# A change to a kernel

A Trainium2 kernel in raw Bass. Each change is traced through the code before it is run; then its result is given, and at the end why.

## The inputs

From the reference program:

~~~python
D_MODEL = 2048
BATCH = 1
SEQ = 256
DEPTH = 2
PLE_DIM = 256
POOL_EXPAND = 2
E_POOL = POOL_EXPAND * D_MODEL
POOL_WINDOWS = (2, 4, 8, 16)
N_POOL_GROUPS = len(POOL_WINDOWS)
G_POOL = E_POOL // N_POOL_GROUPS
N_HEADS = D_MODEL // 128
Q_RANK = 512
KV_RANK = 512
NOPE_DIM = 128
ROPE_DIM = 64
V_DIM = 128
QK_DIM = NOPE_DIM + ROPE_DIM
E_MLA = N_HEADS * V_DIM
ROPE_THETA = 10000.0
Q_BLOCK = 128
SM_SCALE = QK_DIM ** -0.5
NEG_INF = -1e30
EPS = 1e-6
N_POOL_LAYERS = (DEPTH + 1) // 2
N_MLA_LAYERS = DEPTH // 2
MLA_IN_DIM = Q_RANK + KV_RANK + ROPE_DIM + E_MLA
DEPTH_2 = 1
MEM_LEN = 256
HEAD_DIM = 64
A_WIDTH = 3 * D_MODEL // 8
A_HEADS = A_WIDTH // HEAD_DIM
A_PATTERNS = ((128, 1), (512, 4), (2048, 16))
B_WIDTH = D_MODEL // 4
B_HEADS = B_WIDTH // HEAD_DIM
BLOCK_Q = 128
C_HEADS = 4
C_VW = 3 * D_MODEL // 8
C_DV = C_VW // C_HEADS
C_DK = C_DV // 2
C_KW = C_HEADS * C_DK
C_GATE_RANK = 16
C_GATE_TAU = 16.0
C_CHUNK = 64
MIX_WIDTH = A_WIDTH + B_WIDTH + C_VW
def setup_inputs(seed=0):
    out = dict(first_inputs(seed))
    for name, value in second_inputs(seed + 1).items():
        if name != "x":
            out[name + "_2"] = value
    return out
def setup_inputs(seed=0):
    import zlib
    import numpy as np
    out = dict(_drawn_inputs(seed))
    spreads = {}
    factors = {'pool_scale': 2.949,
     'mla_q_norm': 4.87,
     'mla_kv_norm': 3.716,
     'ple_norm': 8.0,
     'mem_norm_2': 8.0,
     'f_bias_2': 64.0,
     'c_gate_b_2': 7.554,
     'c_norm_2': 5.779,
     'norm_cross_2': 8.0,
     'conv_b_2': 38.233,
     'norm_ffn_2': 8.0}
    for name, (base, spread) in spreads.items():
        noise = np.random.default_rng([zlib.crc32(name.encode()), seed]).standard_normal(out[name].shape)
        drawn = base * np.exp(spread * noise) if base else spread * noise
        out[name] = __import__('jax').numpy.asarray(drawn.astype(out[name].dtype))
    for name, factor in factors.items():
        out[name] = (out[name] * factor).astype(out[name].dtype)
    return out
~~~

## The kernel

This version passes the check below. Parts that the changes do not touch are left out, as marked.

~~~python
import math
from collections import defaultdict, namedtuple
from contextlib import ExitStack, contextmanager
import numpy as np
import concourse.bass as bass
from concourse import mybir
F32, F32R, I32 = mybir.dt.float32, mybir.dt.float32r, mybir.dt.int32
ACT = mybir.ActivationFunctionType
ALU = mybir.AluOpType
AXX = mybir.AxisListType.X
D = 2048
T = 256
KT = D // 128
NCH = D // 512
# ... lines 15 to 35 left out
MIN_W = (Q_RANK + KV_RANK + ROPE + D) // 7
ZW = 480
Z_COLS = [(c * ZW, min(ZW, Z_W - c * ZW)) for c in range(13)]
Z_ORDER = [12, 8, 9, 10, 11, 0, 1, 2, 3, 4, 5, 6, 7]
# ... lines 40 to 45 stand in the diff
           ("heads", 48, 12), ("mla_out", 32, 4), ("proj1", 4, 4), ("gate1", 32, 4), ("ckv", 16, 2), ("z", 104, 13),
           ("out2", 32, 4), ("cq", 8, 1), ("co", 8, 4), ("up", 176, 22), ("down", 96, 4)]
UNITS_END = {n: sum(u for _, u, _ in LINEARS[:k + 1]) for k, (n, _, _) in enumerate(LINEARS)}
CHUNKS_END = {n: sum(c for _, _, c in LINEARS[:k + 1]) for k, (n, _, _) in enumerate(LINEARS)}
# ... lines 50 to 53 left out
HEAD_UNITS = {c: UNITS_END["uq"] + sum(8 if kind == "gate" else 2 for kind, _ in HEAD_CHUNKS[:n + 1]) for n, c in enumerate(HEAD_CHUNKS)}
# ... lines 55 to 64 left out
def laid_out(inputs):
# ... lines 66 to 68 left out
    for _, name, row in GAINS:
        v = inputs[name] if row is None else inputs[name][row]
        columns.append(np.asarray(v).reshape(-1, 128).T)
# ... lines 72 to 74 left out
def shape_constants():
    s, t = np.arange(128)[:, None], np.arange(256)[None, :]
    ident = np.eye(128, dtype=np.float32)
# ... lines 78 to 98 left out
    for size in (128, 64, 32, 16, 8, 4, 2):
        mid = b // size * size + size // 2
        decay.append(((b >= mid) & (a >= mid) & (a <= b)) | ((b < mid) & (a > b) & (a < mid)))
        masks.append((a // size == b // size) & (b % size >= size // 2) & (a % size < size // 2))
# ... lines 103 to 106 left out
    return {"ident": ident, "edge": edge.reshape(1, 64), "causal": causal, "rel": rel, "decay": decay,
# ... lines 108 to 110 left out
class Tally:
    def __init__(self):
        self.n, self.reg, self.per = defaultdict(int), None, {}
    def at(self, name, k=0):
        v = self.n.get(name, 0) + k
        return self.reg * self.per[name] + v if self.reg is not None and self.per.get(name) else v
    def add(self, name, k=1):
        self.n[name] = self.n.get(name, 0) + k
    @contextmanager
    def loop(self, reg, turns, **per):
# ... lines 121 to 123 left out
        got = {k: v - begin.get(k, 0) for k, v in self.n.items() if v != begin.get(k, 0)}
        assert got == {k: v for k, v in per.items() if v}, f"loop counts {got}, said {per}"
        for k, v in got.items():
            self.n[k] = begin.get(k, 0) + turns * v
        self.reg, self.per = None, {}
def units_of(nkt, width=512):
    if nkt == FKT:
        return [(2 * u, 2 * u + 1) for u in range(19)] + [(k,) for k in range(38, 43)]
    per = 1024 // width if width < 256 else 2
    return [tuple(range(k, min(k + per, nkt))) for k in range(0, nkt, per)]
def build(nc, a, out):
# ... lines 135 to 137 left out
    def S(name):
        if name not in sems:
            sems[name] = ctx.enter_context(nc.semaphore(name))
        return sems[name]
    base = (nc.sbuf_base + 63) // 64 * 64
    limit = nc.sbuf_usable_end
    def at(name, off, shape, dt=F32):
        size = int(np.prod(shape[1:])) * 4
        assert base + off + size <= limit, (name, base + off + size - limit)
        return nc.alloc_sbuf_tensor_at(name, shape, dt, offset=base + off)[:]
# ... lines 148 to 156 left out
    ident = fixed("identity", [128, 128])
# ... lines 158 to 170 left out
    xh, xl = xhl[:, :, 0, :], xhl[:, :, 1, :]
# ... lines 172 to 273 left out
    ps = ctx.enter_context(nc.psum_tensor("ps", [128, 8, 512], F32))[:]
    def MM(s, tt):
        return ps[:, 2 * s + tt, :]
    def TB(b):
        return ps[:, 4 + b, :]
# ... lines 279 to 293 left out
    w_in2, w_out2 = weights(a["w_in_2"][0]), weights(a["w_out_2"][0])
# ... lines 295 to 313 left out
    def head_chunk_out(eng, kind, c):
        set_read(eng, CHUNKS_END["uq"] + HEAD_CHUNKS.index((kind, c)))
# ... lines 316 to 319 left out
    def z_chunk_out(eng, c):
        set_read(eng, CHUNKS_END["ckv"] + Z_ORDER.index(c))
    def chunk_out(eng, linear, c, of=4):
        n = CHUNKS_END[linear] - of + c
# ... lines 324 to 329 left out
    AT = {"mla": 0, "a": 16, "b": 28, "cross": 36, "end": 40}
    def heads_done(eng, before):
        eng.wait_ge(S("at_done"), AT[before] + 4)
    CROSS = Attention("cross", 4, 128, 128, 256)
    def over_heads(eng, t, parts, step, behind=0, **per_turn):
        before = None
# ... lines 336 to 351 left out
    def _(sp):
        t = Tally()
        def unit(src, kts, width):
            slot = t.n.get("unit", 0) % RAW
            sp.wait_ge(S("w_lo"), t.at("unit", 1))
            if t.reg is not None:
                sp.sem_inc(S("units_begun"), 1)
            n = len(kts) * width
            dst = raw[:, slot, 0:n].rearrange("p (k n) -> p k n", n=width)
            sp.dma_start(dst, src).then_inc(S(f"raw_full{slot}"), 16)
            t.add("unit")
        def chunk(w, nkt, col, width=512):
            for kts in units_of(nkt, width):
                unit(w[:, kts[0]:kts[-1] + 1, bass.ds(col, width)], kts, width)
# ... lines 366 to 378 left out
        for n, kts in enumerate(units_of(KT)):
            if n in X_BEFORE:
                x_piece(X_BEFORE.index(n))
# ... lines 382 to 389 left out
        with sp.Fori(0, 2) as g, t.loop(g, 2, unit=32):
# ... lines 391 to 396 left out
        def layer_end(n):
            for c in range(NCH):
# ... lines 399 to 409 left out
                chunk(w_ukv, 4, c * 512)
        columns(w_mout)
        layer_end(1)
        for c in range(2):
# ... lines 414 to 422 stand in the diff
            chunk(w_co, 4, c * 512)
        with sp.Fori(0, 10) as g, t.loop(g, 10, unit=16):
            chunk(w_up, KT, g * 512 + D_FF)
            chunk(w_up, KT, g * 512)
        chunk(w_up, KT, 5120 + D_FF, 384)
        chunk(w_up, KT, 5120, 384)
        for c in range(NCH):
# ... lines 430 to 437 left out
    def _(pe):
        t = Tally()
        pe.sem_inc(S("w_used"), RING)
        def take_bank():
            b = t.n.get("bank", 0) % 4
# ... lines 443 to 446 left out
        def to_bank(src, f0, tiles=2):
            b = take_bank()
            for k in range(tiles):
                for tt in range(2):
                    f = f0 + k * 128
                    last = pe.transpose(TB(b)[:, k * 256 + tt * 128:k * 256 + tt * 128 + 128], src[:, tt, f:f + 128], ident)
            last.then_inc(S("t_full"), 1)
        def xpose(src, nkt, ready=None):
            for g in range(nkt // 2):
# ... lines 456 to 461 left out
                if k % 2 == 0:
                    g = total - n + k // 2
                    pe.wait_ge(S(f"t_free{g % 4}"), g // 4 + 2)
            return ready
# ... lines 466 to 473 stand in the diff
                units = [units[g] for g in order]
            for kts in units:
                slot = t.n.get("unit", 0) % RING
                pe.wait_ge(S("w_lo"), t.at("unit", RAW + 1))
                for n, k in enumerate(kts):
                    if ready:
                        ready(k)
                    wh = w_hi[:, slot, n * width:(n + 1) * width]
                    wl = w_lo[:, slot, n * width:(n + 1) * width]
                    for tt in range(2):
                        tok = slice(tt * 128, tt * 128 + 128)
                        dst = MM(s, tt)[:, 0:width]
                        pe.matmul(dst, xhi[:, k, tok], wh, start=k == units[0][0], stop=False)
                        pe.matmul(dst, xhi[:, k, tok], wl, start=False, stop=False)
                        last = pe.matmul(dst, xlo[:, k, tok], wh, start=False, stop=k == units[-1][-1])
                last.then_inc(S("w_used"), 1)
                t.add("unit")
                if kts is units[-1]:
                    t.add("chunk")
                    t.add(f"set{s}")
                yield
        def feature_chunk(xs, nkt, banks, width=512, ready=None):
            s = t.n.get("chunk", 0) % 2
            pe.wait_ge(S(f"mm_free{s}"), t.at(f"set{s}", 1))
            for kts in units_of(nkt, width):
                slot = t.n.get("unit", 0) % RING
                pe.wait_ge(S("w_lo"), t.at("unit", RAW + 1))
                for n, k in enumerate(kts):
                    if ready:
                        ready(k)
                    for j in range(width // 128):
                        cols = slice(n * width + j * 128, n * width + j * 128 + 128)
# ... lines 506 to 508 left out
                        last = pe.matmul(bank[:, 0:T], w_lo[:, slot, cols], xs[:, k, 0, :],
                                         start=False, stop=k == nkt - 1, skip_group_check=True)
# ... lines 511 to 515 left out
        def feature_pairs(xhi, xlo, nkt, width=512, ready=None):
            s = t.n.get("chunk", 0) % 2
            pe.wait_ge(S(f"mm_free{s}"), t.at(f"set{s}", 1))
            for kts in units_of(nkt, width):
                slot = t.n.get("unit", 0) % RING
                pe.wait_ge(S("w_lo"), t.at("unit", RAW + 1))
                for n, k in enumerate(kts):
                    if ready:
                        ready(k)
                    for j in range(width // 128):
                        cols = slice(n * width + j * 128, n * width + j * 128 + 128)
                        wh, wl = w_hi[:, slot, cols], w_lo[:, slot, cols]
                        dst = MM(s, j // 2)[:, (j % 2) * T:(j % 2) * T + T]
                        pe.matmul(dst, wh, xhi[:, k, :], start=k == 0 and j % 2 == 0, stop=False, skip_group_check=True)
                        pe.matmul(dst, wh, xlo[:, k, :], start=False, stop=False, skip_group_check=True)
                        last = pe.matmul(dst, wl, xhi[:, k, :], start=False, stop=k == nkt - 1, skip_group_check=True)
# ... lines 532 to 536 left out
        def first_chunk(src, source_ready=None, width=512, banks_ready=None, run=chunk, early=0):
            first = t.n["bank"] - early
            ahead = 2 if early == 2 else 3
            def ready(k):
                if k % 2 == 0:
                    if early <= k // 2 + ahead < KT // 2:
                        turn(src, source_ready, k // 2 + ahead)
                    n = first + k // 2
# ... lines 545 to 549 left out
            run(xh, xl, KT, width, ready)
# ... lines 551 to 559 left out
        def linear(src, source_ready=None, banks_ready=None, early=0, last=None):
            first_chunk(src, source_ready, banks_ready=banks_ready, early=early)
            for c in range(3):
                chunk(xh, xl, KT, ready=last if c == 2 else None)
        def columns(xhi=xh, xlo=xl, nkt=KT, turns=2, ready=None, width=512):
            with pe.Fori(0, turns) as g, t.loop(g, turns, unit=2 * len(units_of(nkt)), chunk=2, set0=1, set1=1):
                for c in range(2):
                    chunk(xhi, xlo, nkt, width, ready if c == 0 else None)
        def split_ready(name, before=0):
            return lambda k: pe.wait_ge(S(name), before + k // 2 + 1) if k % 2 == 0 else None
        ready = split_ready("x_split")
# ... lines 571 to 583 left out
        def pool_group(pooled, first=False):
# ... lines 585 to 597 left out
        columns(yh, yl, 32, ready=lambda k: pe.wait_ge(S("y_lo"), Y_PIECES.index(k) + 1) if k in Y_PIECES else None)
# ... lines 599 to 620 left out
        chunk(qlh, qll, 4, ready=q_banks[0])
# ... lines 622 to 624 left out
        for _ in range(2):
# ... lines 626 to 628 left out
        for tt in range(2):
            last = pe.transpose(TB(b)[0:64, tt * 128:tt * 128 + 128], kpe[:, tt, :], ident)
        last.then_inc(S("t_full"), 1)
        for _ in range(3):
# ... lines 633 to 656 left out
        def heads_out(g):
# ... lines 658 to 663 left out
            pe.wait_ge(S("at_done"), 4 + (2 * g + 2 if g < 3 else HEADS))
# ... lines 665 to 670 left out
        out_units = chunk_units(xh, xl, KT, 512, out_ready)
        def mla_heads():
            T_BANK, S_BANK, P_BANK, O_BANK = (TB((t.n["bank"] + b) % 4) for b in range(4))
            for i in range(HEADS + 3):
# ... lines 675 to 695 left out
                if i >= 3:
                    hd = i - 3
                    pe.wait_ge(S("at_PTE"), 5 + hd)
                    pe.wait_ge(S("at_done"), 4 + hd)
# ... lines 700 to 718 left out
        for _ in out_units:
            pass
        for _ in range(NCH - 1):
# ... lines 722 to 726 left out
        def attention(parts, chunks):
            def scores(j, head):
# ... lines 729 to 731 left out
                pe.wait_ge(S("at_done"), t.at("at", j))
# ... lines 733 to 749 left out
            def step(j, head):
# ... lines 751 to 756 left out
                if head(0):
# ... lines 758 to 761 left out
                    for tt in range(2):
                        pe.transpose(B[0:at.d, tt * 128:tt * 128 + 128], q_st[:, tt, 0:at.d], ident)
                        last = pe.transpose(B[0:at.d, 256 + tt * 128:384 + tt * 128], k_st[:, tt, 0:at.d], ident)
# ... lines 765 to 771 left out
            pe.wait_ge(S("at_done"), t.at("at", 4))
        ready_ple = split_ready("p_split", 1)
        layer_end(1, ready_ple, None)
        chunk(xh, xl, KT, ready=split_ready("mem_split"))
# ... lines 776 to 778 left out
        pe.matmul(TB(b)[0:A_H, 0:384], reltab, relone, start=True, stop=True).then_inc(S("t_full"), 1)
        updated1 = lambda g: gated(pe, 1, g // 2 + 1)
        chunk(xh, xl, KT, ready=early_turns(h, updated1, 6))
        first_chunk(h, updated1, Z_COLS[12][1], early=6)
        def z_units(chunks):
            for c in chunks:
                yield from chunk_units(xh, xl, KT, Z_COLS[c][1])
        for u, _ in enumerate(z_units([8])):
            if u == 2:
                z_chunk_out(pe, 12)
                b = take_bank()
                for tt in range(2):
                    last = pe.transpose(TB(b)[0:16, tt * 128:tt * 128 + 128], z[:, tt, Z_GL:Z_GL + 16], ident)
                last.then_inc(S("t_full"), 1)
        for u, _ in enumerate(z_units([9])):
            if u == 2:
                banks_read(pe, t)
                for tt in range(2):
                    b = take_bank()
                    pe.matmul(TB(b)[:, 0:C_KW], glt[:, tt * 128:tt * 128 + 128], w2a, start=True, stop=True).then_inc(S("t_full"), 1)
        def decay_sums(lv):
            pe.wait_ge(S("gla_e"), lv)
            for hd in range(C_H):
                for tt in range(2):
                    o = TB(hd // 2)[0:C_DK, (hd % 2) * 256 + tt * 128:(hd % 2) * 256 + tt * 128 + 128]
                    last = pe.matmul(o, lgd[:, tt, hd * C_DK:hd * C_DK + C_DK], dmat[:, tt if lv == 0 else lv + 1, :], start=True, stop=True)
            last.then_inc(S("gla_d"), 1)
        def gla_products(k, q, tiles):
            for n, (ktok, qtok) in enumerate(tiles):
                for hd in range(C_H):
                    last = pe.matmul(TB(2 + n)[:, hd * 128:hd * 128 + 128], k[:, hd, ktok], q[:, hd, qtok], start=True, stop=True)
            last.then_inc(S("gla_p"), 1)
        tok0, tok1 = slice(0, 128), slice(128, 256)
        for u, _ in enumerate(z_units([10])):
            if u == 0:
                pe.wait_ge(S("log_forget"), 1)
                b = take_bank()
                pe.matmul(TB(b)[0:B_H, 0:256], lf8[:, 0, :], trio, start=True, stop=False)
                pe.matmul(TB(b)[0:B_H, 128:256], lf8[:, 1, :], trio[:, 0:128], start=False, stop=True).then_inc(S("t_full"), 1)
            if u == 1:
                z_chunk_out(pe, 9)
            if 1 <= u <= 4:
                hd = u - 1
                b = take_bank()
                for m, c0 in enumerate((Z_QC, Z_KC)):
                    for tt in range(2):
                        last = pe.transpose(TB(b)[0:C_DK, m * 256 + tt * 128:m * 256 + tt * 128 + 128],
                                            z[:, tt, c0 + hd * C_DK:c0 + hd * C_DK + C_DK], ident)
# ... lines 827 to 833 left out
        for lv in range(8):
            if lv < 7:
                decay_sums(lv + 1)
            next(z_left)
# ... lines 838 to 840 left out
            for _ in range(2):
                next(z_left)
        assert next(z_left, None) is None
        for u, _ in enumerate(z_units([2])):
            if u == 0:
# ... lines 846 to 848 left out
                for hd in range(C_H):
                    v0, v1 = (z[:, tt, Z_VC + hd * C_DV:Z_VC + (hd + 1) * C_DV] for tt in range(2))
                    pe.matmul(TB(hd)[:, 0:C_DV], gat[:, 0, hd, :], v0, start=True, stop=True)
                    pe.matmul(TB(hd)[:, C_DV:2 * C_DV], gat[:, 2, hd, :], v0, start=True, stop=False)
                    last = pe.matmul(TB(hd)[:, C_DV:2 * C_DV], gat[:, 1, hd, :], v1, start=False, stop=True)
                last.then_inc(S("gla_o"), 1)
        for _ in z_units([3]):
            pass
        def mix_source(g):
            if g < 3:
                return 256 * g
# ... lines 860 to 879 stand in the diff
        MIX_BANK = [MM((CHUNKS_END["z"] - 1) % 2, n) for n in range(2)]
        def hybrid_heads():
            T_BANK, S_BANK, P_BANK, O_BANK = (TB(b) for b in range(4))
            A0_ = AT["a"]
            out_units = None
            for i in range(HYB_HEADS + 3):
                if i >= 3:
# ... lines 887 to 889 left out
                    for n in range(3):
                        last = pe.transpose(P_BANK[:, n * 128:n * 128 + 128], HLG[hd % 3][:, n * 128:n * 128 + 128], ident)
                    last.then_inc(S("at_PT"), 1)
                if i == 0:
                    next(z_left)
                if i < HYB_HEADS:
# ... lines 896 to 902 left out
                    for tt in range(2):
                        pe.transpose(T_BANK[0:64, tt * 128:tt * 128 + 128], z[:, tt, q0:q0 + 64], ident)
                        last = pe.transpose(T_BANK[0:64, 256 + tt * 128:384 + tt * 128], z[:, tt, k0:k0 + 64], ident)
                    last.then_inc(S("at_T"), 1)
# ... lines 907 to 920 stand in the diff
                    if hd in (0, 6, A_H):
                        z_chunk_out(pe, {0: 3, 6: 4, A_H: 7}[hd])
                    pe.wait_ge(S("at_PTE"), A0_ + 5 + hd)
                    pe.wait_ge(S("at_done"), A0_ + 4 + hd)
                    for n, (q, kb) in enumerate(((0, 0), (1, 0), (1, 1))):
                        last = pe.matmul(O_BANK[:, q * 64:q * 64 + 64], HPT[hd % 2][:, n, :], z[:, kb, v0:v0 + 64], start=kb == 0, stop=kb == q)
                    last.then_inc(S("at_O"), 1)
                if 1 <= i <= HYB_HEADS:
                    hd = i - 1
                    if i == 1:
                        pe.wait_ge(S("a_padded"), 1)
# ... lines 932 to 934 left out
                    pe.wait_ge(S("at_TE"), A0_ + hd + 1)
                    pe.wait_ge(S("at_L"), A0_ + hd)
                    for q, (c0, nk) in enumerate(((0, 128), (128, 256))):
                        last = pe.matmul(S_BANK[:, c0:c0 + nk], HQK[hd % 2][:, 0, q * 128:q * 128 + 128], HQK[hd % 2][:, 1, 0:nk], start=True, stop=True)
# ... lines 939 to 951 stand in the diff
        attention([CROSS], "cq")
        xpose(cot, 4)
        ready = last_banks(2)
        for c in range(NCH):
            chunk(xh[:, 12:16], xl[:, 12:16], 4, ready=ready if c == 0 else None)
# ... lines 957 to 968 left out
        feature_chunk(xhl, KT, 1, ready=rstd_row)
        pe.wait_ge(S("ffn_row_read"), 1)
        with pe.Fori(0, 9) as g, t.loop(g, 9, unit=16, chunk=2, set0=1, set1=1):
# ... lines 972 to 978 left out
        for c in range(NCH):
            chunk(fyh, fyl, FKT, ready=None if c else y_ready)
        assert t.n["unit"] == TOTAL_UNITS and t.n["chunk"] == CHUNKS_END["down"], t.n
    @block.scalar
    def _(act):
        t = Tally()
        def hi(k):
            for _ in range(k):
                u = t.n.get("unit", 0)
                if t.reg is not None or u < TOTAL_UNITS:
                    slot = u % RAW
                    full = 16 * (u // RAW + 1)
                    act.wait_ge(S(f"raw_full{slot}"), t.reg * (t.per["unit"] * 16 // RAW) + full if t.reg is not None else full)
                    act.wait_ge(S("w_used"), t.at("unit", 1))
                    act.activation(w_hi[:, u % RING, :], raw[:, slot, :], ACT.Copy).then_inc(S("w_hi"), 1)
                t.add("unit")
        def chunk(units):
            hi(units)
            s = t.n.get("chunk", 0) % 2
            t.add("chunk")
            act.wait_ge(S("w_used"), t.at("unit", RING - LEAD))
            return s
        def skip(units):
            hi(units)
            t.add("chunk")
        def xpose_hi(dst, nkt, g0=None):
            for g in range(nkt // 2):
                act.wait_ge(S("t_full"), t.at("bank", 1))
                bank = TB(t.n["bank"] % 4)
                if g0 is None:
                    last = act.activation(dst[:, 2 * g:2 * g + 2, :], bank.rearrange("p (k n) -> p k n", n=T), ACT.Copy)
                else:
                    for k in range(2):
                        last = act.activation(dst[:, 2 * g + k, :], bank[:, k * 256:k * 256 + 256], ACT.Copy,
                                              scale=gain[:, g0 + 2 * g + k:g0 + 2 * g + k + 1])
                last.then_inc(S("x_hi"), 1)
                t.add("bank")
        def square(src, dst, scale=1.0, width=512):
            if t.n.get("junk"):
                act.wait_ge(S("junk_written"), t.at("junk"))
            act.activation(junk[:, 0:width], src, ACT.Square, scale=scale, accum_out=dst).then_inc(S("junk_written"), 1)
            t.add("junk")
        def group(g, g0=None, src=None, slot=None, features=None):
            if features is None:
                xpose_hi(xh[:, 2 * g:2 * g + 2, :], 2, None if g0 is None else g0 + 2 * g)
            else:
                split_hi(xh, features, g, g0)
# ... lines 1026 to 1074 left out
        def split_hi(dst, src, g, g0):
            for k in range(2 * g, 2 * g + 2):
                last = act.activation(dst[:, k, :], src[:, k, :], ACT.Copy, scale=gain[:, g0 + k:g0 + k + 1])
            last.then_inc(S("x_hi"), 1)
# ... lines 1079 to 1082 left out
        for g in range(KT // 2):
            if 2 * g in X_PIECES:
                act.wait_ge(S(f"x_in{X_PIECES.index(2 * g)}"), 16)
# ... lines 1086 to 1090 left out
        def lo_part_out(banks, dst=part, nt=4):
# ... lines 1092 to 1094 left out
            act.activation(dst, lo_half(banks)[:, 0:nt, :], ACT.Copy).then_inc(S("lo_part"), 1)
            t.add("part")
        def pooled_hi(g, c):
            act.wait_ge(S("pooled"), 2 * g + c + 1)
            act.activation(phl[:, 4 * c:4 * c + 4, 0, :], wsum[g % 2][:, :, PAD:], ACT.Copy).then_inc(S("pooled_hi"), 1)
# ... lines 1100 to 1102 left out
        def y_hi(n):
            k = slice(Y_PIECES[n], Y_PIECES[n + 1])
            act.activation(yh[:, k, :], y32[:, k, :], ACT.Copy).then_inc(S("y_hi"), 1)
# ... lines 1106 to 1171 left out
        def split_p(n):
            act.wait_ge(S(f"ple_in{n}"), 16)
            act.activation(ph, pfeat, ACT.Copy).then_inc(S("x_hi"), 1)
# ... lines 1175 to 1186 left out
        for tt in range(2):
# ... lines 1188 to 1191 left out
        for tt in range(2):
# ... lines 1193 to 1201 left out
        for tt in range(2):
# ... lines 1203 to 1205 left out
        for tt in range(2):
# ... lines 1207 to 1234 left out
        def q_pe_out(tt):
            for half in range(2):
                b = t.n["bank"] % 4
                act.wait_ge(S("t_full"), t.at("bank", 1))
                act.activation(qpt[:, half * 4:half * 4 + 4, tt * 128:tt * 128 + 128], TB(b).rearrange("p (m n) -> p m n", n=128),
                               ACT.Copy).then_inc(S(f"t_free{b}"), 1)
# ... lines 1241 to 1249 left out
        def mla_heads():
            T_BANK, P_BANK = (TB((t.n["bank"] + b) % 4) for b in (0, 2))
            for i in range(HEADS + 3):
                hi(min(1, STEP_UNITS[i]))
                if i >= 3:
                    hd = i - 3
                    act.wait_ge(S("at_PT"), hd + 1)
                    act.activation(MPT[hd % 2].rearrange("p k n -> p (k n)"), P_BANK[:, 0:384], ACT.Copy).then_inc(S("at_PTE"), 1)
                if i < HEADS:
                    act.wait_ge(S("at_T"), i + 1)
                    act.activation(MQK[i % 2], T_BANK.rearrange("p (m n) -> p m n", m=2), ACT.Copy).then_inc(S("at_TE"), 1)
# ... lines 1261 to 1278 left out
        def attention(parts):
            def step(j, head):
                if head(3):
                    s, (at, hd) = slot(j, 3), head(3)
                    act.wait_ge(S("at_PT"), t.at("at", j - 2))
                    act.activation(PTS[s].rearrange("p k n -> p (k n)")[:, 0:at.keys0 + 256], TB(s)[:, 0:at.keys0 + 256], ACT.Copy)\
                       .then_inc(S("at_PTE"), 1)
                if head(0):
                    s, (at, hd) = slot(j, 0), head(0)
                    act.wait_ge(S("at_T"), t.at("at", 1 + j))
                    act.activation(QK[s][0:at.d], TB(s)[0:at.d, :].rearrange("p (m n) -> p m n", m=2), ACT.Copy).then_inc(S("at_TE"), 1)
# ... lines 1290 to 1298 left out
        for c in range(NCH):
# ... lines 1300 to 1314 left out
        def z_out(s, c):
            col, width = Z_COLS[c]
            read_out(s, lambda tt: z[:, tt, col:col + width], scale=9, width=width)
# ... lines 1318 to 1337 left out
        for u in range(8):
# ... lines 1339 to 1341 left out
            if 1 <= u <= 4:
# ... lines 1343 to 1345 left out
                act.activation(gq[:, hd, :], TB(b)[0:C_DK, 0:256], ACT.Copy, scale=C_DK ** -0.5)
                act.activation(gk[:, hd, :], TB(b)[0:C_DK, 256:512], ACT.Copy).then_inc(S(f"t_free{b}"), 1)
# ... lines 1348 to 1368 left out
            if u == 4:
                act.wait_ge(S("gla_ms"), 1)
                act.activation(cst[:, 1, :], cst[:, 0, :], ACT.Sqrt).then_inc(S("gla_root"), 1)
        z_out(chunk(0), 2)
# ... lines 1373 to 1381 stand in the diff
            act.wait_ge(S("mix_ready"), 1)
            for i in range(HYB_HEADS + 3):
                hi(min(1, HYB_UNITS[i]))
                if i >= 3:
                    hd = i - 3
                    act.wait_ge(S("at_PT"), A0_ + hd + 1)
                    act.activation(HPT[hd % 2].rearrange("p k n -> p (k n)"), P_BANK[:, 0:384], ACT.Copy).then_inc(S("at_PTE"), 1)
                if i < HYB_HEADS:
                    act.wait_ge(S("at_T"), A0_ + i + 1)
                    act.activation(HQK[i % 2][0:64], T_BANK[0:64, :].rearrange("p (m n) -> p m n", m=2), ACT.Copy).then_inc(S("at_TE"), 1)
                if 2 <= i < HYB_HEADS + 2:
                    hd = i - 2
                    act.wait_ge(S("at_L"), A0_ + hd + 1)
                    for q, (c0, n) in enumerate(((0, 128), (128, 256))):
# ... lines 1396 to 1417 stand in the diff
        read_out(first_chunk(GAIN["cross"], h, 10, early=6), lambda tt: cqt[:, tt, :], scale=10)
        attention([CROSS])
        heads_done(act, "end")
        xpose_hi(xh[:, 12:16], 4)
        for c in range(NCH):
            skip(2)
# ... lines 1424 to 1431 left out
        with act.Fori(0, 9) as g, t.loop(g, 9, unit=16, chunk=2, conv=1, part=2):
# ... lines 1433 to 1442 left out
        def y_hi(n):
            k = slice(8 * n, min(8 * n + 8, FKT))
            act.wait_ge(S("y_pairs"), 2 * n + 2 if n < 4 else 11)
            act.activation(fyh[:, k, :], fy[:, k, :], ACT.Copy).then_inc(S("fy_hi"), 1)
# ... lines 1447 to 1466 left out
        for c in range(NCH):
            skip(len(units_of(FKT)) - (0 if c else 3))
            if c:
                square_out(c - 1)
        square_out(NCH - 1)
# ... lines 1472 to 1475 left out
    def _(dve):
# ... lines 1477 to 1482 left out
        dve.sem_inc(S("at_done"), 4)
# ... lines 1484 to 1488 left out
        def lo(k):
            for _ in range(k):
                u = t.n.get("unit", 0)
                if t.reg is not None or u < TOTAL_UNITS:
                    dve.wait_ge(S("w_hi"), t.at("unit", 1))
                    dve.tensor_tensor(w_lo[:, u % RING, :], raw[:, u % RAW, :], w_hi[:, u % RING, :].bitcast(F32), ALU.subtract)\
                       .then_inc(S("w_lo"), 1)
                t.add("unit")
        def chunk(units):
            lo(units)
            s = t.n.get("chunk", 0) % 2
            t.add("chunk")
            dve.wait_ge(S("w_used"), t.at("unit", RING - LEAD))
            return s
        def skip(units):
            lo(units)
            t.add("chunk")
        def xpose_lo(dst, hi_part, nkt, g0=None):
            for g in range(nkt // 2):
                dve.wait_ge(S("x_hi"), t.at("xh", 1))
                b = t.n["bank"] % 4
                if g0 is None:
                    k = slice(2 * g, 2 * g + 2)
                    last = dve.tensor_tensor(dst[:, k, :], TB(b).rearrange("p (k n) -> p k n", n=T), hi_part[:, k, :].bitcast(F32),
                                             ALU.subtract)
                else:
                    for k in range(2):
                        c = g0 + 2 * g + k
                        last = dve.scalar_tensor_tensor(dst[:, 2 * g + k, :], TB(b)[:, k * 256:k * 256 + 256], gain[:, c:c + 1],
# ... lines 1518 to 1521 left out
        def group(g, g0=None, features=None, sem=None):
# ... lines 1523 to 1525 left out
            else:
                split_lo(xl, xh, features, g, g0, sem)
# ... lines 1528 to 1547 left out
        def mean(slot, width, cols=NCH):
            link(dve.reduce_sum(ms[:, slot, :], sums[:, slot, :, 0:cols], AXX))
            dve.tensor_scalar(ms[:, slot, :], ms[:, slot, :], 1.0 / width, EPS, ALU.mult, ALU.add).then_inc(S("mean_square"), 1)
# ... lines 1551 to 1554 left out
        def norm(slot, width=D):
# ... lines 1556 to 1558 left out
        def split_lo(dst, hi_part, src, g, g0, sem):
            dve.wait_ge(S("x_hi"), t.at("xh", 1))
# ... lines 1561 to 1580 left out
        for tt in range(2):
# ... lines 1582 to 1605 left out
        def mean_of_window(g):
# ... lines 1607 to 1611 left out
            dve.scalar_tensor_tensor(sw[:, :, PAD:], sw[:, :, PAD:], 1.0 / w, uw[:, :, PAD:], ALU.mult, ALU.subtract).then_inc(S("pooled"), 1)
# ... lines 1613 to 1642 left out
        def y_lo(n):
            k = slice(Y_PIECES[n], Y_PIECES[n + 1])
            dve.wait_ge(S("y_hi"), n + 1)
            dve.tensor_tensor(yl[:, k, :], y32[:, k, :], yh[:, k, :].bitcast(F32), ALU.subtract).then_inc(S("y_lo"), 1)
# ... lines 1647 to 1778 left out
        def split_p():
            dve.wait_ge(S("x_hi"), t.at("xh", 1))
            dve.tensor_tensor(pl, pfeat, ph.bitcast(F32), ALU.subtract).then_inc(S("p_split"), 1)
# ... lines 1782 to 1805 left out
        for tt in range(2):
# ... lines 1807 to 1818 left out
        def mla_heads():
            S_BANK, O_BANK = (TB((t.n["bank"] + b) % 4) for b in (1, 3))
            dve.wait_ge(S("causal_in"), 16)
            for i in range(HEADS + 3):
                lo(min(1, STEP_UNITS[i]))
                if i >= 3:
# ... lines 1825 to 1832 left out
                    last.then_inc(S("at_done"), 1)
# ... lines 1834 to 1851 left out
        def attention(parts):
# ... lines 1853 to 1863 left out
            def output(j, head):
# ... lines 1865 to 1870 left out
                last.then_inc(S("at_done"), 1)
# ... lines 1872 to 1879 left out
        for c in range(1, NCH):
            skip(8)
# ... lines 1882 to 1887 left out
        skip(8)
        t.add("bank")
        for u in range(8):
            lo(1)
            if u == 2:
                gate_columns_out(dve)
                link(dve.tensor_tensor(la[:, :, C_KW:C_KW + B_H], z[:, :, Z_FL:Z_FL + B_H], fbias.unsqueeze(1).broadcast_to([128, 2, B_H]), ALU.add))
                for tt in range(2):
                    dve.wait_ge(S("t_full"), t.at("bank", 1))
                    b = t.n["bank"] % 4
                    dve.tensor_copy(la[:, tt, 0:C_KW], TB(b)[:, 0:C_KW]).then_inc(S(f"t_free{b}"), 1)
# ... lines 1899 to 1901 left out
                dve.scalar_tensor_tensor(la, la, 0.0, lm, ALU.max, ALU.subtract).then_inc(S("gate_abs"), 1)
            if u == 6:
                dve.wait_ge(S("gate_exp"), 2)
                link(dve.tensor_tensor(lgd, lm, la, ALU.subtract))
                dve.tensor_scalar(lf8, lgd[:, :, C_KW:C_KW + B_H], 8.0, None, ALU.mult).then_inc(S("log_forget"), 1)
        t.add("chunk")
        def attn_part(tt, lv, first=False):
            src = TB(2 + tt).rearrange("p (h n) -> p h n", h=C_H)
            if first:
# ... lines 1911 to 1966 left out
        skip(0)
        skip(8)
        dve.wait_ge(S("mix_ready"), 1)
        for n in range(2):
            last = dve.memset(HQK[n][64:128].rearrange("p m n -> p (m n)"), 0.0)
        last.then_inc(S("a_padded"), 1)
        def mix_lo(n):
# ... lines 1974 to 1981 stand in the diff
            A0_ = AT["a"]
            dve.wait_ge(S("rel_in"), 64)
            for i in range(HYB_HEADS + 3):
                lo(min(1, HYB_UNITS[i]))
                if i >= 3:
# ... lines 1987 to 1992 left out
                    last.then_inc(S("at_done"), 1)
                if 1 <= i <= HYB_HEADS:
# ... lines 1995 to 1998 left out
                        last = dve.scalar_tensor_tensor(HLG[hd % 3][:, c0:c0 + nk], S_BANK[:, c0:c0 + nk], 64 ** -0.5, mask[:, 256 - nk:256],
                                                        ALU.mult, ALU.add)
                    link(last)
# ... lines 2002 to 2017 stand in the diff
        def add_chunk(s, col):
            for tt in range(2):
                hc = h[:, tt, bass.ds(col, 512)]
# ... lines 2021 to 2027 stand in the diff
            else:
                add_chunk(chunk(8), c * 512)
        first_chunk(GAIN["cross"], 10, early=6)
        attention([CROSS])
        xpose_lo(xl[:, 12:16], xh[:, 12:16], 4)
        for c in range(NCH):
            add_chunk(chunk(2), c * 512)
# ... lines 2035 to 2039 left out
        for tt in range(2):
            last = dve.tensor_scalar(diag[:, tt, :], ident, rstd[:, 11, tt:tt + 1], None, ALU.mult)
# ... lines 2042 to 2086 left out
        def y_lo(n):
            k = slice(8 * n, min(8 * n + 8, FKT))
            dve.wait_ge(S("fy_hi"), n + 1)
            dve.tensor_tensor(fyl[:, k, :], fy[:, k, :], fyh[:, k, :].bitcast(F32), ALU.subtract).then_inc(S("fy_lo"), 1)
# ... lines 2091 to 2099 left out
        with dve.Fori(0, 8) as g, t.loop(g, 8, unit=16, chunk=2, chain=7, conv=1, pair=1, part=2):
# ... lines 2101 to 2140 left out
        dve.wait_ge(S("final_gained"), NCH)
        for tt in range(2):
# ... lines 2143 to 2146 left out
    def _(pool):
# ... lines 2148 to 2173 left out
        for tt in range(2):
# ... lines 2175 to 2199 left out
        for tt in range(2):
            last = pool.tensor_tensor(mc8[:, tt], mc8[:, tt], cnb.unsqueeze(1).broadcast_to([128, C_H, C_DV]), ALU.mult)
        last.then_inc(S("rc_gate"), 1)
        for b in range(B_H):
            q, k = HQK[b % 2][:, 0, :], HQK[b % 2][:, 1, :]
            pool.wait_ge(S("at_S"), AT["b"] + b - 1)
# ... lines 2206 to 2238 left out
~~~

## The check

Each version is built for the chip and then run in the instruction-level simulator with its race detector on. The run must end, and the outputs must be finite and agree with the reference within bounds. A version can fail by a data race, a semaphore race, a deadlock, NaN or inf, wrong values, a read of memory that it has not written, or a refusal by the build. The simulator fills memory that was never written with NaN and refuses most reads of bytes that still belong to an earlier tile.

## Change 1, to the kernel above

~~~diff
--- before.py
+++ after.py
@@ -40,6 +40,7 @@
 HYB_HEADS = A_H + B_H
 HYB_UNITS = [3, 3] + [2] * 13 + [0] * (HYB_HEADS + 3 - 15)
 OUT_ORDER = [0, 1, 2, 5, 6, 7, 3, 4]
+OUT_UNITS = [(0, g) for g in OUT_ORDER[:7]] + [(1, g) for g in OUT_ORDER[:3]] + [(0, OUT_ORDER[7])] + [(1, g) for g in OUT_ORDER[3:]]
 assert Z_FL == 8 * ZW and 12 * ZW <= Z_W - 16
 RAW, RING, LEAD = 8, 4, 3
 LINEARS = [("pool", 160, 24), ("pool_out", 64, 4), ("proj0", 4, 4), ("gate0", 32, 4), ("mla_in", 24, 3), ("uq", 12, 6),
@@ -414,9 +415,9 @@
             chunk(w_ckv, KT, c * 512)
         for c in Z_ORDER:
             chunk(w_in2, KT, *Z_COLS[c])
-        for g in OUT_ORDER:
-            unit(w_out2[:, 2 * g:2 * g + 2, 0:512], (2 * g, 2 * g + 1), 512)
-        for c in range(1, NCH):
+        for c, g in OUT_UNITS:
+            unit(w_out2[:, 2 * g:2 * g + 2, c * 512:c * 512 + 512], (2 * g, 2 * g + 1), 512)
+        for c in range(2, NCH):
             chunk(w_out2, KT, c * 512)
         chunk(w_cq, KT, 0)
         for c in range(NCH):
@@ -466,8 +467,8 @@
         def chunk(xhi, xlo, nkt, width=512, ready=None):
             for _ in chunk_units(xhi, xlo, nkt, width, ready):
                 pass
-        def chunk_units(xhi, xlo, nkt, width=512, ready=None, order=None):
-            s = t.n.get("chunk", 0) % 2
+        def chunk_units(xhi, xlo, nkt, width=512, ready=None, order=None, first=True):
+            s = t.n.get("chunk", 0) % 2 if first else 1 - t.n["chunk"] % 2
             pe.wait_ge(S(f"mm_free{s}"), t.at(f"set{s}", 1))
             units = units_of(nkt, width)
             if order:
@@ -860,20 +861,33 @@
             return Z_QB + 256 * (g - 3) if g < 5 else Z_RC + 256 * (g - 5)
         def mix_turn(n):
             g = OUT_ORDER[n]
-            if n >= 2:
-                pe.wait_ge(S("mix_TE"), n - 1)
+            if n >= 3:
+                pe.wait_ge(S("mix_TE"), n)
             if g >= 5:
                 pe.wait_ge(S("mix_ready"), 1)
             else:
                 pe.wait_ge(S("at_done"), 4 + AT["a"] + 4 * g + 4)
+            bank = MIX_BANK[n % 2] if n < 7 else TB(0)
             for k in range(2):
                 for tt in range(2):
                     f = mix_source(g) + k * 128
-                    last = pe.transpose(MIX_BANK[n % 2][:, k * 256 + tt * 128:k * 256 + tt * 128 + 128], z[:, tt, f:f + 128], ident)
+                    last = pe.transpose(bank[:, k * 256 + tt * 128:k * 256 + tt * 128 + 128], z[:, tt, f:f + 128], ident)
+            last.then_inc(S("mix_T"), 1)
+        def mix_turn_tile(k):
+            if k:
+                pe.wait_ge(S("mix_TE"), 1)
+            else:
+                pe.wait_ge(S("at_done"), 4 + AT["a"] + 4)
+            for tt in range(2):
+                last = pe.transpose(TB(3)[:, 256 + tt * 128:384 + tt * 128], z[:, tt, k * 128:k * 128 + 128], ident)
             last.then_inc(S("mix_T"), 1)
         def mix_split(k):
             if k % 2 == 0:
-                pe.wait_ge(S("mix_TE"), OUT_ORDER.index(k // 2) + 1)
+                pe.wait_ge(S("mix_TE"), OUT_ORDER.index(k // 2) + 2)
+        def mix_banks_read(k):
+            if k == 0:
+                pe.wait_ge(S("mix_TE"), 8)
+            mix_split(k)
         def z_head(hd):
             return (hd * 64, Z_KA + hd * 64, Z_VA + hd * 64) if hd < A_H else tuple(c + (hd - A_H) * 64 for c in (Z_QB, Z_KB, Z_VB))
         z_left = z_units([4, 5, 6, 7])
@@ -907,14 +921,17 @@
                 if i and HYB_UNITS[i]:
                     next(z_left)
                 if i == 15:
+                    out_units = [chunk_units(xh, xl, KT, 512, mix_split, OUT_ORDER)]
+                if 15 <= i <= 21:
+                    next(out_units[0])
+                if i == 15:
                     set_read(pe, CHUNKS_END["z"] - 1)
-                    mix_turn(0)
                     mix_turn(1)
-                    out_units = chunk_units(xh, xl, KT, 512, mix_split, OUT_ORDER)
-                if 16 <= i <= 21:
-                    next(out_units)
-                if 16 <= i <= 20:
-                    mix_turn(i - 14)
+                if 15 <= i <= 19:
+                    mix_turn(i - 13)
+                if i == HYB_HEADS + 2:
+                    out_units.append(chunk_units(xh, xl, KT, 512, mix_banks_read, OUT_ORDER, first=False))
+                    next(out_units[1])
                 if i >= 3:
                     hd = i - 3
                     v0 = z_head(hd)[2]
@@ -939,13 +956,18 @@
                     last.then_inc(S("at_S"), 1)
                 for _ in range(HYB_UNITS[i] - 1):
                     next(z_left)
+                if i in (13, 14):
+                    mix_turn_tile(i - 13)
             t.add("at", HYB_HEADS)
+            next(out_units[1])
             mix_turn(7)
-            for _ in out_units:
-                pass
+            next(out_units[1])
+            for units in out_units:
+                for _ in units:
+                    pass
         hybrid_heads()
         pe.wait_ge(S("at_done"), 4 + AT["cross"])
-        for c in range(1, NCH):
+        for c in range(2, NCH):
             chunk(xh, xl, KT, ready=early_turns(h, lambda g: chunk_out(pe, "out2", g // 2), 6) if c == NCH - 1 else None)
         first_chunk(h, lambda g: chunk_out(pe, "out2", g // 2), early=6)
         evacuated(pe, "cq")
@@ -1373,9 +1395,12 @@
         z_out(chunk(8), 3)
         def mix_hi(n):
             g = OUT_ORDER[n]
-            act.wait_ge(S("mix_T"), n + 1)
-            act.activation(xh[:, 2 * g:2 * g + 2, :], MM((CHUNKS_END["z"] - 1) % 2, n % 2).rearrange("p (k n) -> p k n", n=T), ACT.Copy)\
-               .then_inc(S("x_hi"), 1)
+            act.wait_ge(S("mix_T"), n + 2)
+            bank = MM((CHUNKS_END["z"] - 1) % 2, n % 2) if n < 7 else TB(0)
+            act.activation(xh[:, 2 * g:2 * g + 2, :], bank.rearrange("p (k n) -> p k n", n=T), ACT.Copy).then_inc(S("x_hi"), 1)
+        def mix_hi_tile(k):
+            act.wait_ge(S("mix_T"), k + 1)
+            act.activation(xh[:, k, :], TB(3)[:, 256:512], ACT.Copy).then_inc(S("x_hi"), 1)
         def hybrid_heads():
             T_BANK, P_BANK = TB(0), TB(2)
             A0_ = AT["a"]
@@ -1396,22 +1421,25 @@
                         last = act.activation(HLG[hd % 3][:, c0:c0 + n], HLG[hd % 3][:, c0:c0 + n], ACT.Exp, bias=hnmx[:, hd % 4, q:q + 1],
                                               accum_out=hpsm[:, hd % 4, q:q + 1])
                     last.then_inc(S("at_P"), 1)
+                if 15 <= i <= 22:
+                    hi(1)
                 if i == 15:
-                    mix_hi(0)
                     mix_hi(1)
-                if 16 <= i <= 21:
-                    hi(1)
-                if 16 <= i <= 20:
-                    mix_hi(i - 14)
+                if 15 <= i <= 19:
+                    mix_hi(i - 13)
                 hi(max(0, HYB_UNITS[i] - 1))
                 if i in (2, 6, 10, 14):
                     z_out(chunk(0), i // 4 + 4)
+                if i in (13, 14):
+                    mix_hi_tile(i - 13)
             t.add("at", HYB_HEADS)
+            hi(1)
             mix_hi(7)
             hi(2)
             t.add("chunk")
+            skip(5)
         hybrid_heads()
-        for c in range(1, NCH - 1):
+        for c in range(2, NCH - 1):
             skip(8)
         early_groups(6, GAIN["cross"], h, 10)
         t.add("chunk")
@@ -1974,8 +2002,13 @@
             g = OUT_ORDER[n]
             k = slice(2 * g, 2 * g + 2)
             dve.wait_ge(S("x_hi"), t.at("xh", 1))
-            dve.tensor_tensor(xl[:, k, :], MM((CHUNKS_END["z"] - 1) % 2, n % 2).rearrange("p (k n) -> p k n", n=T), xh[:, k, :].bitcast(F32),
+            bank = MM((CHUNKS_END["z"] - 1) % 2, n % 2) if n < 7 else TB(0)
+            dve.tensor_tensor(xl[:, k, :], bank.rearrange("p (k n) -> p k n", n=T), xh[:, k, :].bitcast(F32),
                               ALU.subtract).then_inc(S("mix_TE"), 1)
+            t.add("xh")
+        def mix_lo_tile(k):
+            dve.wait_ge(S("x_hi"), t.at("xh", 1))
+            dve.tensor_tensor(xl[:, k, :], TB(3)[:, 256:512], xh[:, k, :].bitcast(F32), ALU.subtract).then_inc(S("mix_TE"), 1)
             t.add("xh")
         def hybrid_heads():
             S_BANK, O_BANK = TB(1), TB(3)
@@ -2002,16 +2035,18 @@
                     for q, (c0, nk) in enumerate(((0, 128), (128, 256))):
                         last = dve.reduce_max(hnmx[:, hd % 4, q:q + 1], HLG[hd % 3][:, c0:c0 + nk], AXX, negate=True)
                     last.then_inc(S("at_L"), 1)
+                if 15 <= i <= 22:
+                    lo(1)
                 if i == 15:
-                    mix_lo(0)
                     mix_lo(1)
-                if 16 <= i <= 21:
-                    lo(1)
-                if 16 <= i <= 20:
-                    mix_lo(i - 14)
+                if 15 <= i <= 19:
+                    mix_lo(i - 13)
                 lo(max(0, HYB_UNITS[i] - 1))
+                if i in (13, 14):
+                    mix_lo_tile(i - 13)
             t.add("at", HYB_HEADS)
             t.add("chunk", 4)
+            lo(1)
             mix_lo(7)
             lo(2)
         hybrid_heads()
@@ -2021,7 +2056,8 @@
                 last = dve.tensor_tensor(hc, hc, MM(s, tt), ALU.add)
             last.then_inc(S(f"mm_free{s}"), 1)
         add_chunk(chunk(0), 0)
-        for c in range(1, NCH):
+        add_chunk(chunk(5), 512)
+        for c in range(2, NCH):
             if c == NCH - 1:
                 early_groups(6, GAIN["cross"])
                 add_chunk(chunk(0), c * 512)
~~~

### Trace

1. The hunks, in order.
 - `OUT_UNITS`: a 16-entry order for output chunks 0 and 1.
 - The DMA stream follows `OUT_UNITS`; its plain loop starts at chunk 2.
 - `chunk_units` gains `first`, which picks accumulator set `s`.
 - PE mix code: `mix_turn` waits are shifted and turn 7 uses `TB(0)`; new `mix_turn_tile` writes `TB(3)[:, 256:512]`; `mix_split` is offset by one; new `mix_banks_read`.
 - PE head loop: output units at i=15..21, a second generator at i=22, tiles at i=13 and 14.
 - ACT and DVE: `mix_hi_tile`/`mix_lo_tile`, shifted counts, units at i=15..22, later chunk loops start at 2.

2. Is the weight order the same on both sides? `OUT_UNITS` is (0;0,1,2,5,6,7,3), (1;0,1,2), (0;4), (1;5,6,7,3,4). With HYB_HEADS=20 the loop runs i=0..22. PE takes seven chunk-0 units at i=15..21, one chunk-1 unit at i=22, then two more around `mix_turn(7)`, then the one left in chunk 0 and the five left in chunk 1. These are the same 16 in the same order. ACT handles 8+1+2+5 and DVE 8+1+2+0+5, also 16.

3. Which accumulator sets are used? At i=15 the chunk count is Z=CHUNKS_END["z"], so chunk 0 takes set Z%2. The second generator starts at i=22, before chunk 0 adds to the count, and takes `1 - t.n["chunk"] % 2`, the other set. That set holds MIX_BANK. `mix_banks_read` waits `mix_TE` ≥ 8 before the first start matmul. Tiles give 1 and 2 and turn n gives n+2, so 8 means turn 6 has been read. Only turns 1..6 use MIX_BANK, so the overwrite is closed.

4. Do the shifted counts agree? PE posts `mix_T` as tile 0→1, tile 1→2, turn 1→3, ..., turn 7→9. ACT waits k+1 and n+2. Turn 3 waits `mix_TE` ≥ 3, which is turn 1 on the same bank; turn 6 waits 6, which is turn 4. `mix_split` for g=0 needs 2, for g=3 (index 6) needs 8, and for g=4 needs 9. All fit.

5. Does writing `xh[:, 0, :]` at i=13 destroy the input of z chunk 7? HYB_UNITS gives 3+3+2*9=24 units before i=11, so chunk 7's k=0,1 unit runs at i=11. At i=13 the units are 28 and 29, k=8..11. ACT waits on `mix_T` from a later transpose, and MATMULs complete in program order by the Trainium skill's TensorE page. Tiles 0 and 1 touch only finished k; groups 1 onward are written after i=14.

6. Are the mixed sources finished? Tile 0 waits `at_done` ≥ 4+16+4, heads 0..3, which covers columns 0..255 for both tiles. Turn 2 at i=15 needs heads 0..11; head 11 is output at i=14. Turn 6 at i=19 needs 16 heads, whose last was output at i=18. Turn 7 comes after the loop. No circular wait appears here.

7. Is there a deadlock in the weight ring? `chunk` waits `w_used` at `RING - LEAD`, so ACT and DVE run three units ahead. With the z units numbered from 0, ACT at i=15 makes unit 35, which needs 32 consumed; PE has consumed units 0..31 by i=14. After the loop it makes unit 43, which needs 40; PE's i=22 unit is 39, the 40th. DVE `chunk(0)` then waits for 43 consumed, and unit 42 is (0,4). `chunk(5)` waits for 48. These counts close.

8. `TB(0)` for turn 7: the last T transpose is head 19, and PE's S product for it at i=20 waits `at_TE`, so ACT has read it. PE waits `mix_TE` ≥ 9 before unit (0,4), so the early transposes that come later cannot overrun this bank.

9. `TB(3)` for the tiles: it is also O_BANK, where heads write columns 0:128. Is DVE's read of O ordered with the tile write to columns 256:512? At i=13 PE issues O for head 10 (`at_O`), then S for head 12, one z unit, then tile 0. Tile 0's only wait is `at_done` ≥ 24. Head 10's output being read would be `at_done` ≥ 16+4+11=31. The O product itself waited for `A0_ + 4 + hd` = 30, which covers heads up to 9.

10. Can another wait in between stand in for it? S for head 12 waits `at_L` ≥ A0+12, covering heads up to 11, which DVE makes at i=12. DVE's read of O for head 10 is in its i=13 step. The z unit waits for `w_lo` of unit 29, which DVE produced three units ahead, before its i=13 step. Neither covers the read. PE may therefore transpose into `TB(3)` while DVE reads `TB(3)[:, 0:128]`.

11. Are the neighbouring accesses closed? ACT's tile 0 read precedes its `at_PTE` for head 11, for which PE waits before the next O, so that pair is ordered. DVE's `mix_lo_tile(0)` comes after the `at_done` for head 10, and O for head 11 waits only for that count (31). PE can thus write columns 0:128 while DVE reads 256:512. Tile 1 waits `mix_TE` ≥ 1, a DVE i=13 event, so DVE's read of head 11's O at i=14 is also unordered with it. O at i=15 does follow `mix_TE` ≥ 2.

12. Do disjoint columns excuse this? The Trainium skill's PSUM page says that two engines on one bank and quadrant collide whether or not the bytes overlap, that the hardware does not arbitrate, and that semaphores should guard by bank. Both accesses cover all 128 partitions of one bank. Written-bits are not the trouble: each O group is complete before a transpose on the same queue.

13. Weighing: unit order, counts, ring and data flow close. What remains is the unordered sharing of bank `TB(3)` between the tile transposes and DVE's O reads, first at i=13, then DVE's tile read against the next O product. No bytes overlap, and one z unit of matmuls usually separates the first pair in time, so the outcome hangs on the bank rule being enforced. The forecast is a bank conflict reported as a data race.

Verdict before the run: it fails with a data race (chance of passing: 42 in 100).

### Result

The version failed with a data race.

~~~text
PsumBankConflict: PSUM bank conflict (core 0): DVE READ(ps) and the earlier PE WRITE(ps) both use PSUM bank 7, partitions 0-31, and nothing orders them: the earlier instruction is PE instruction #7739 and engine DVE is only synchronized with PE instructions through #7723.
Prior Instruction I-9507 :  PE Matmult out=[dt.float32@ps_set+3968:[[4096, 128], [1, 128]]] in=[dt.float32@identity_53_set:[[128, 128], [1, 128]], dt.float32@z_143_set+6168:[[12336, 128], [1, 128]]] start_tensor_calc=True stop_tensor_calc=True is_transpose=True tile_size=(128, 128) tile_position=(0, 0)  update:S[mix_T]++1
Current Instruction I-18250 : DVE TensorScalarPtr wait:S[dve_chain]>=160 out=[dt.float32@z_143_set+640:[[12336, 128], [1, 64]]] in=[dt.float32@ps_set+3584:[[4096, 128], [1, 64]], dt.float32@hybrid_prob_scale_153_set+4:[[8, 128], [1, 1]]] op0=AluOpType.mult reverse0=False op1=AluOpType.bypass reverse1=False apply_transpose=False is_tensor_scalar_addr=False is_scalar_tensor_tensor=False is_tensor_tensor_scan=False negate_second_output=False 
~~~

## Trying a fix

Steps 9 to 11 found this: bank 7 is `TB(3)`. PE #7739 is tile 0's second transpose (+3968 is column 384); DVE's read feeds head 10 (z+640), known only through PE #7723. The repair tried here orders both tiles after O reads, and head 11's O after tile 0's.

~~~diff
--- before.py
+++ after.py
@@ -877,6 +877,5 @@
             if k:
                 pe.wait_ge(S("mix_TE"), 1)
-            else:
-                pe.wait_ge(S("at_done"), 4 + AT["a"] + 4)
+            pe.wait_ge(S("at_done"), 4 + AT["a"] + 11 + k)
             for tt in range(2):
                 last = pe.transpose(TB(3)[:, 256 + tt * 128:384 + tt * 128], z[:, tt, k * 128:k * 128 + 128], ident)
@@ -940,4 +939,6 @@
                     pe.wait_ge(S("at_PTE"), A0_ + 5 + hd)
                     pe.wait_ge(S("at_done"), A0_ + 4 + hd)
+                    if i == 14:
+                        pe.wait_ge(S("mix_TE"), 1)
                     for n, (q, kb) in enumerate(((0, 0), (1, 0), (1, 1))):
                         last = pe.matmul(O_BANK[:, q * 64:q * 64 + 64], HPT[hd % 2][:, n, :], z[:, kb, v0:v0 + 64], start=kb == 0, stop=kb == q)
~~~

Tiles 0 and 1 now wait for `at_done` 31 and 32, the outputs of heads 10 and 11. O for head 11 waits for `mix_TE` 1, which follows both reads of tile 0. O for head 12 already follows `mix_TE` 2. The new waits need only PE work already issued, including the ring's units, so a cycle looks unlikely. A second conflict hidden later, around `MIX_BANK` or `TB(0)`, is the remaining risk. Chance of passing: 85 in 100.

The patched version passed the check.

The pass confirms that the waits at 31 and 32 and the `mix_TE` wait at i=14 together leave no conflict reported; no hunk ran alone, and the patched version was not run on a chip. That `at_done` follows DVE's reads of O rests in part on left-out lines (1987 to 1992); only the increment `last.then_inc(S("at_done"), 1)` after them is printed. This cures the fault with real orderings. It gives up tile 0's and tile 1's overlap with DVE's O reads, and head 11's O product can no longer overlap DVE's read of tile 0. The early tiles stay.

## Why change 1 failed

The bank rule decides the case: two engines on one bank and quadrant need an order between them, whichever columns they touch. The check enforces it, and the Trainium skill's PSUM page states it. By that page an overlap on a chip raises `PSUM_COLLISION` and corrupts reads; whether the two accesses overlap in time there was not run. Before the change no tile stood in `TB(3)`.

The trace in hindsight. Steps 9 and 10 decided it, and they hold: the tile's wait falls short of the O read, and the O product's wait, the `at_L` wait and the z unit give no cover.

Step 11's two further pairs, DVE's tile 0 read against head 11's O and tile 1 against DVE's read of head 11's O, were not named by the message. The patched version orders both, by the i=14 `mix_TE` wait and by 32, but no run showed either pair failing alone.

The trace passed over two pairs: ACT's read of tile 0 against DVE's read of head 10's O, and ACT's read of tile 1 against DVE's read of head 11's O. The bank rule covers two reads as well, and of DVE's reads ACT's wait on `mix_T` carries no more than PE's own waits before the tile. The waits at 31 and 32 order these pairs too; no run shows whether the check would report them.

Step 7's three-unit lead rests in part on left-out start-up lines, as does step 11's `at_PTE` base.

To carry over. When a change puts new data into unused columns of a PSUM bank already in use, check that each access to the new columns has an order with each access that another engine makes to the same bank and 32-partition quadrant, reads included. For each pair, compute the semaphore value that marks the end of the earlier access.
